# A change to a kernel

A Trainium2 kernel in raw Bass. Each change is traced through the code before it is run; then its result is given, and at the end why.

## The inputs

From the reference program:

~~~python
D_MODEL = 2048
BATCH = 1
SEQ = 256
DEPTH = 1
HEAD_DIM = 64
ATTN_HEADS = D_MODEL // 128
KV_HEADS = ATTN_HEADS // 4
Q_DIM = ATTN_HEADS * HEAD_DIM
KV_DIM = KV_HEADS * HEAD_DIM
WINDOW = 128
ATTN_BLOCK = 128
ROPE_THETA = 10000.0
D_INNER = D_MODEL
SSM_HEAD_DIM = 64
SSM_HEADS = D_INNER // SSM_HEAD_DIM
SSM_GROUPS = 4
D_STATE = 128
CONV_WIDTH = 4
CHUNK = 128
CONV_DIM = D_INNER + 2 * SSM_GROUPS * D_STATE
FFN_HIDDEN = -(-(8 * D_MODEL) // (3 * 256)) * 256
PLE_DIM = 256
IN_DIM = Q_DIM + 2 * KV_DIM + D_INNER + CONV_DIM + SSM_HEADS + 2 * D_MODEL
NORM_EPS = 1e-6
SSM_NORM_EPS = 1e-5
ATTN_WIDTH = D_MODEL // 2
N_Q_HEADS = ATTN_WIDTH // HEAD_DIM
N_KV_HEADS = N_Q_HEADS // 4
GQA_GROUP = N_Q_HEADS // N_KV_HEADS
N_BRANCH = 3
CMP_LEN = 32
CMP_STRIDE = 16
CMP_OVERLAP = CMP_LEN // CMP_STRIDE
SLC_LEN = 64
SLC_TOPK = 16
WINDOW_2 = 512
Q_BLOCK = 64
CONV_CHANNELS = D_MODEL - ATTN_WIDTH
CONV_TAPS = 31
D_MIX = ATTN_WIDTH + CONV_CHANNELS
FFN_CONV_TAPS = 3
def setup_inputs(seed=0):
    out = dict(first_inputs(seed))
    for name, value in second_inputs(seed + 1).items():
        if name != "x":
            out[name + "_2"] = value
    return out
def setup_inputs(seed=0):
    import zlib
    import numpy as np
    out = dict(_drawn_inputs(seed))
    spreads = {}
    factors = {'conv_b': 3.386,
     'd_skip': 3.203,
     'sinks': 7.612,
     'g_ple': 6.527,
     'mix_norm_g_2': 5.321,
     'cmp_pos_2': 2.846,
     'conv_b_2': 20.484,
     'conv_ln_g_2': 18.064,
     'conv_ln_b_2': 37.871,
     'ffn_norm_g_2': 3.89,
     'ffn_conv_b_2': 22.066,
     'final_norm_g_2': 22.075}
    for name, (base, spread) in spreads.items():
        noise = np.random.default_rng([zlib.crc32(name.encode()), seed]).standard_normal(out[name].shape)
        drawn = base * np.exp(spread * noise) if base else spread * noise
        out[name] = __import__('jax').numpy.asarray(drawn.astype(out[name].dtype))
    for name, factor in factors.items():
        out[name] = (out[name] * factor).astype(out[name].dtype)
    return out
~~~

## The kernel

This version passes the check below. Parts that the changes do not touch are left out, as marked.

~~~python
from collections import deque
import numpy as np
import concourse.bass as bass
from concourse import mybir
F32 = mybir.dt.float32
F32R = mybir.dt.float32r
I32 = mybir.dt.int32
ALU = mybir.AluOpType
ACT = mybir.ActivationFunctionType
AXX = mybir.AxisListType.X
ADD, SUB, MUL, MAX, MIN = ALU.add, ALU.subtract, ALU.mult, ALU.max, ALU.min
P = 128
T = 256
D = 2048
KD = D // P
FFN = 5632
NEG = -1e30
NSUB = 4
NRAW = 4
NHL = 5
LEAD = 4
AFTER_FULL = 2
HOLD = 2
# ... lines 24 to 30 stand in the diff
SSD = dict(xt=0, xd=0, bnc=0, st=1, ng0=2, stg=2, e0=3, ng1=3, mt0=4, e1=4, mt1=5, y0=5, yo0=5, ng2=6, e2=7, y1=7, yo1=7, mt2=7, ng3=7, e3=9, y2=9, yo2=10, mt3=10, y3=11, yo3=12)
SSD_END = max(SSD.values())
SSD_PE = sorted("y0 y1 y2 y3 xt st".split(), key=SSD.get)
SSD_D = sorted("yo0 yo1 yo2 yo3 xd mt0 mt1 mt2 mt3 ng0 ng1 ng2 ng3".split(), key=SSD.get)
SSD_A = sorted("bnc stg e0 e1 e2 e3".split(), key=SSD.get)
MIXER = 'a0 g0 m0 a1p m1p g1 a2 k0S k1pS g2 v0 a3p g3 q0S2 v1ph q1ph q2ph q3ph xCh yS'.split()
PARK_EVERY = 6
MATS = ["triu", "negT", "ident", "ones"]
VECS = [("g_mix", 16), ("cw", 96), ("cb", 24), ("g_ssd", 16), ("dsk", 16), ("g_ffn", 16), ("g_ple", 16),
        ("gm2", 16), ("cw2", 248), ("g_fin", 16), ("cb2", 8), ("lng", 8), ("lnb", 8), ("gf2", 16),
        ("fcw", 264), ("fcb", 88), ("gfin2", 16), ("invf", 1)]
VOFF = {}
_o = 0
for _n, _w in VECS:
    VOFF[_n] = (_o, _w)
    _o += _w
NVEC = _o
def _bucket(dist):
    n = np.maximum(dist, 0)
    nf = np.maximum(n, 1).astype(np.float32)
    large = 16 + (np.log(nf / np.float32(16)) / np.float32(np.log(8.0)) * np.float32(16)).astype(np.int32)
    return np.where(n < 16, n, np.minimum(large, 31))
_ends = [d for d in range(17, 257) if d == 256 or _bucket(np.array(d)) != _bucket(np.array(d - 1))]
RUNS = [(int(_bucket(np.array(a))), a, b - a) for a, b in zip([16] + _ends, _ends)]
N_LOOKUPS = len(RUNS) + 3
class Steps:
    def __init__(self, nc, name, *names):
        self.sem = nc.alloc_semaphore(name)
        self.n = len(names) or 1
        self.place = {s: j + 1 for j, s in enumerate(names)}
    def at(self, i, s=None):
# ... lines 62 to 68 stand in the diff
    def __init__(self, plan):
        self.plan, self.todo, self.live, self.width = plan, deque(), [], 1
    def extend(self, stages):
        self.todo.extend(stages)
    def step(self):
        while self.todo and len(self.live) < self.width:
            if isinstance(self.todo[0], int):
                if self.live:
                    break
                self.width = self.todo.popleft()
            else:
                name, i, phases = self.todo.popleft()
                self.live.append([name, i, deque(phases)])
        for stage in list(self.live):
            name, i, phases = stage
            if phases:
                ph = phases.popleft()
                if ph is not None:
                    self.plan.append((name, i, ph))
            else:
                self.live.remove(stage)
    def drain(self):
        while self.todo or self.live:
            self.step()
    def left(self, name, n):
        return not self.todo and all(x[0] == name and len(x[2]) <= n for x in self.live)
    def holds(self, name, i):
        return any(x[:2] == [name, i] for x in self.live) or any(
            not isinstance(x, int) and x[:2] == (name, i) for x in self.todo)
def stage(name, i, n, late=0, gaps=()):
    out = [None] * late
    for ph in range(n):
        out.append(ph)
        if ph in gaps:
            out.append(None)
    return (name, i, out)
class Unit:
    def __init__(self, w, row0, nk, c0, rhs, ev, i, nc=256, more=0, nat=False, gens=(), gens2=(), before=(), mid=(),
                 banks=(0, 1, 2), pace=1, hold=0, k0=0, mode="one", quick=False):
        self.w, self.row0, self.nk, self.c0, self.rhs, self.ev, self.i = w, row0, nk, c0, rhs, ev, i
        self.nc, self.nat, self.gens, self.gens2 = nc, nat, list(gens), list(gens2)
        self.mode, self.more = mode, more
        self.quick = quick
        self.ends = {"ev_pg": 5, "ev_z": 5, "ev_ga": 2}.get(ev, 1)
        self.before, self.mid, self.banks, self.pace, self.hold, self.k0 = before, mid, banks, pace, hold, k0
def attn1_stage(t, late):
    return stage("attn1", t, 4, late, (1, 2))
def attn2_stage(t, late):
    return stage("attn2", t, HEAD_END + 1, late)
def all_units():
    us = []
    add = lambda *p, **k: us.append(Unit(*p, **k))
    order = lambda i: "turn" if i else "joint"
    wide = (0, 1, 2, 3)
    for i in range(4):
        add("w_in", 0, 16, 256 * i, "U1", "ev_q", i, mode=order(i), mid=(("norm", 0, 0),) if i == 0 else (), hold=QHOLD if i == 0 else 0,
            banks=(3, 4) if i == 1 else (0, 1, 2),
            gens=([2, stage("rotary", 0, 3)] if i == 0 else []) + [("rope_q", i, [None] * (0 if i else 2) + [0, None, 1])])
    add("w_in", 0, 16, 1024, "U1", "ev_k", 0, mode="turn", gens2=[stage("full_u1", 0, 4)], gens=[("rope_k", 0, [0, None, 1, 2, None])])
    add("w_in", 0, 16, 1280, "U1", "ev_v", 0, nc=288, more=6656, nat=True, mode="nat",
        gens=[2] + [attn1_stage(t, LATE if t == 1 else 0) for t in range(8)] + [1, stage("cums", 0, 2)])
    for i in range(12):
        add("w_in", 0, 16, 3584 + 256 * i, "U1", "ev_xbc", i, mode="full" if i < FULL_XBC else "turn",
            gens2=([2] if i == 0 else []) + [stage("conv4", i, 5)] + ([stage("dt", 0, 2)] if i == 0 else [1] if i == 11 else []))
    for i in range(8):
        add("w_in", 0, 16, 6688 + 256 * i, "U1", "ev_ga", i, mode="turn", before=("side",) if i == 0 else (),
            gens=[stage("ssd", g, SSD_END + 1) for g in range(4)] if i == 0 else ())
        add("w_attn_br", 0, 8, 256 * i, "AT", "ev_oa", i, mode="turn")
# ... lines 137 to 163 left out
    for what in MIXER:
        name, i = what[0], int(what[1]) if what[1:2].isdigit() else 0
        opts = what[1:]
        k = dict(banks=(2, 0, 1) if three else (0, 1), before=())
# ... lines 168 to 224 left out
        u.bank, u.turn = b, (0, 1)
# ... lines 226 to 242 left out
    at, size = [], {}
# ... lines 244 to 248 left out
def make_plan(us):
# ... lines 250 to 274 left out
    def bank7_taken():
        for kind, t, ph in reversed(plan):
            if kind == "attn2" and t % 2:
                return any(ATTN2[a] <= ph < ATTN2[b] for a, b in BANK7)
# ... lines 279 to 284 left out
        p, after = divmod(s - quiet, PARK_EVERY)
# ... lines 286 to 336 left out
def hybrid_block_kernel(nc, a, out):
# ... lines 338 to 342 left out
    def place(name, shape, dt=F32, at=None):
# ... lines 344 to 349 left out
        return nc.alloc_sbuf_tensor_at(name, shape, dt, offset=at)
# ... lines 351 to 379 left out
    CBI = place("CBI", [P, 30, 16])
# ... lines 381 to 389 left out
    sc = at_big + 16384
    BCT = place("BCT", [P, 8, T], at=sc)
    COS = place("COS", [P, T], at=sc + 8192)
    SIN = place("SIN", [P, T], at=sc + 9216)
    MK1 = place("MK1", [P, 384], at=sc + 10240)
    SX1 = [place("SX1a", [P, 2, 384], at=sc + 12288), place("SX1b", [P, 2, 384], at=sc + 18432)]
    PT1 = [place("PT1a", [P, 2, 384], at=sc + 15360), place("PT1b", [P, 2, 384], at=sc + 21504)]
    RO = place("RO", [P, 2, 2, T], at=sc + 18432)
    RQ = [RO[:, 0, :, :], RO[:, 1, :, :]]
    PI = place("PI", [P, T], I32, at=sc + 22528)
    XD = place("XD", [P, 2, 512], at=sc + 8192)
    XDS = place("XDS", [P, 512], at=sc + 12288)
    STG = place("STG", [P, 512], at=sc + 14336)
    BNC = place("BNC", [P, 3, P], at=sc + 16384)
    DEC = [place(f"DEC{i}", [P, 4, P], at=sc + 17920 + 2048 * i) for i in range(2)]
    CXE = [place(f"CXE{i}", [P, 4, P], at=sc + 22016 + 2048 * i) for i in range(2)]
    ECS = place("ECS", [P, 4, P], at=sc + 26112)
# ... lines 407 to 409 left out
    Q2 = place("Q2", [P, 8, T], at=at_ch + 16384)
# ... lines 411 to 417 left out
    SCM = [place("SCMa", [P, 2, 2, 15], at=bg + 11520), place("SCMb", [P, 2, 2, 15], at=at_x + 6144)]
# ... lines 419 to 433 left out
    PS = nc.alloc_psum_tensor("PS", [P, 8, 512], F32)
# ... lines 435 to 535 left out
    a1_pe = [steps(f"attn1_pe{u}", "sc", "tr", "o") for u in range(2)]
    a1_d = [steps(f"attn1_d{u}", "n00", "n01", "n10", "n11", "es", "den", "rc") for u in range(2)]
    a1_a = [steps(f"attn1_a{u}", "e0", "e1", "e2", "e3", "es", "p0", "p1", "p2", "p3", "pt") for u in range(2)]
    dt_d, dt_a = steps("dt_d", "x0", "x1", *[f"s{n}" for n in range(2, 27)]), steps("dt_a")
    cum_pe, cum_d, cum_a = steps("cums_pe"), steps("cums_d", "ncs", "cst", "dse"), steps("cums_a")
    evx_d = steps("ev_xbc")
    c4_d = steps("conv4_d", *[f"k{k}m{m}" for k in range(4) for m in range(2)], "tc")
    c4_a = steps("conv4_a", "th", "out")
    ssd_pe = steps("ssd_pe", *[x for s in SSD_PE for x in ({"xt": ["xt", "bc"]}.get(s, [s]))])
    ssd_d = steps("ssd_d", *[x for s in SSD_D for x in (
        {"xd": ["xd0", "xd1", "xds"], "mt2": ["mt2", "cx2"], "mt3": ["mt3", "cx3"]}.get(s, [f"{s}0", f"{s}1"] if s[0] == "y" else [s]))])
    ssd_a = steps("ssd_a", *[x for s in SSD_A for x in (
        [s] if s in ("bnc", "stg") else [f"ex{s[1]}{i}" for i in range(4)] + ([f"ec{s[1]}"] if s[1] in "23" else []))])
    ga_d, ga_a, oa_d = steps("ga_d"), steps("ga_a"), steps("oa_d")
    z_d, z_a = steps("z_d", "z", "a", "tc"), steps("z_a")
    gs_d, gs_a = steps("gs_d"), steps("gs_a")
    os_d = steps("os_d", "a", "b", "c")
    h_d = steps("h_added", "near", "far")
    g1_d, g1_a, u1_d = steps("gate1_d", "z", "g"), steps("gate1_a"), steps("up1_d", "u", "m")
    pp_a = steps("ple_proj")
    pg_d, pg_a, sqb_a, sqb_d = steps("ple_d", "a", "c", "h"), steps("ple_a"), steps("final_squares", "m0", "m1"), steps(
        "final_squares_added")
    jn_pe, jn_d, jn_a = steps("join_pe"), steps("join_d", "rr", "ms", "eps", "rec", "ru"), steps("join_root")
    sh_d, rx_a = steps("scaled_h"), steps("rx_kept")
    ca_d, cg_d, cg_a = steps("conv_a_d"), steps("conv_gate_d", "a", "c", "z"), steps("conv_gate_a")
    cmp_d = steps("compress_in")
    cp_pe, cp_d, cp_a = steps("compress_pe", "w1", "w2"), steps("compress_d", "pb", "gt", "g", "half", "c0", "c1"), steps(
        "compress_a")
    k2_d, v2_a = steps("ev_k2"), steps("ev_v2", "c0", "c1")
    kd2_in = dma("k2_twice")
    q2_d = steps("ev_q2")
    gt_d, gt_a = steps("gate_d"), steps("gate_a", "c0", "c1", "tanh")
    cv_d = [steps(f"conv31_d{m}") for m in range(2)]
    scc_d = steps("conv_sums")
    cst_out, csb_in = dma("sums_by_head"), [dma("sums_lo"), dma("sums_hi")]
    x_again = dma("x_again")
    full_a = {"U1": steps("full_u1")}
    park_in, park_out, park_a, park_d = dma("park_raw"), dma("park_halves"), steps("park_hi"), steps("park_lo")
    LN_D = ["mean"] + [f"s{c}" for c in range(8)] + ["g0", "g1", "g2", "g3", "gg", "rs", "rec"]
    LN_D += [f"{s}{c}" for s in "mz" for c in range(8)]
    ln_pe, ln_d = steps("ln_pe", "sum", "q", "sp"), steps("ln_d", *LN_D)
    ln_a = steps("ln_a", *[f"a{c}" for c in range(8)], "root", *[f"{s}{c + i}" for c in range(0, 8, 2) for s in "ft" for i in range(2)])
    hg_d = steps("half_gains")
    a2_pe = [steps(f"attn2_pe{u}", "sc0", "cmp", "tr0", "o0", "sc1", "trc", "oc", "tr1", "o1") for u in range(2)]
    a2_d = [steps(f"attn2_d{u}", "n000", "n010", "n100", "n110", "cb0", "cb1", "cm", "cs0", "cs1", "cf", "rc0", "rg00",
                  "rg01", "cd", "cr", "cc", "cg0", "cg1", "cx0", "cx1", "n001", "n011", "n101", "n111", "rc1", "rg10",
                  "rg11") for u in range(2)]
    a2_a = [steps(f"attn2_a{u}", *[f"e0{i}" for i in range(4)], "ce", *[f"p0{i}" for i in range(4)], "pt0",
                  *[f"e1{i}" for i in range(4)], "ptc", *[f"p1{i}" for i in range(4)], "pt1") for u in range(2)]
    add_d = steps("conv_half_added")
    g2_d, g2_a, u2_d = steps("gate2_d", "z", *[f"t{k}{m}" for k in (1, 2) for m in range(2)], "g"), steps(
        "gate2_a", "t00", "t01", "th"), steps("up2_d", "z", *[f"t{k}{m}" for k in (1, 2) for m in range(2)], "m")
    u2_a = steps("up2_a", "t00", "t01")
    fin_d, gained, res_d = steps("fin_added", "near", "far"), steps("gained"), steps("result")
    EMPTIED = {"ev_h": (h_d, None), "ev_pp": (pp_a, None),
               "ev_ca": (ca_d, None), "ev_cg": (cg_d, "a"), "ev_cmp": (cmp_d, None), "ev_k2": (k2_d, None),
               "ev_v2": (v2_a, "c1"), "ev_xbc": (evx_d, None), "ev_q2": (q2_d, None), "ev_add": (add_d, None),
               "ev_fin": (fin_d, None)}
    ends = {(u.ev, u.i): u.end for u in units}
    def end_of(ev, i):
        return ends[ev, i]
    ln_after, attn2_after, odd, lnp = {}, {}, None, None
    for kind, i, ph in plan:
        if kind == "attn2" and i % 2:
            for part, _ in BANK7:
                if ATTN2[part] == ph:
                    odd = (i, part)
                    if lnp is not None:
                        attn2_after[odd], lnp = lnp, None
# ... lines 605 to 611 stand in the diff
        def load_x(i):
            src = a["xT"][512 * i:512 * (i + 1), :].rearrange("(t p) n -> p t n", p=P)
            e.dma_start(H[:, 4 * i:4 * i + 4, :], src).then_inc(x_in[i], 16)
        load_x(0)
        for kind, s, _ in plan:
            if kind == "load_w1":
                e.wait_ge(sub_done.sem, end_of("ev_u1", 21))
                e.dma_start(W1[s][:, :, :].rearrange("p l e -> p (l e)"), a["cmp_w1"][s]).then_inc(w1_in[s], 16)
            elif kind == "load_bias":
                e.wait_ge(query_out, 16 * 8)
                e.wait_ge(pg_d.sem, pg_d.at(7, "c"))
                e.dma_start(BM[:, :, :], bass.AP(by_query.tensor, 127, [[16 * 512 - 1, P], [512, 16], [1, T]])).then_inc(
                    bm_in, 16)
            elif kind == "park_in":
                if s:
                    e.wait_ge(park_out, 32 * s)
                else:
                    e.wait_ge(sub_done.sem, end_of("ev_h", 7))
                x = park_list[s]
                e.dma_start(PKR[:, :], a[units[subs[x][0]].w][w_at[x]:w_at[x] + P * words(x)].rearrange(
                    "(p f) -> p f", p=P)).then_inc(park_in, 16)
            if kind != "fetch":
                continue
            w = words(s)
            src = a[units[subs[s][0]].w][w_at[s]:w_at[s] + P * w].rearrange("(p f) -> p f", p=P)
            if s >= NRAW:
                if s - NRAW in split_no:
                    e.wait_ge(split_lo.sem, split_no[s - NRAW] + 1)
                elif s - NRAW in park_no:
                    e.wait_ge(raw_in[s % NRAW], landed[s - NRAW])
                else:
                    e.wait_ge(sub_done.sem, s - NRAW + 1)
            if s in park_no:
                j, p = ring_no[s], park_no[s]
                e.wait_ge(sub_done.sem, ring[j - NHL] + 1)
                if p == 0:
                    e.wait_ge(park_out, 32 * len(park_list))
                e.dma_start(f32(WH[j % NHL][:, :]), halves[p, 0]).then_inc(raw_in[s % NRAW], 16)
                e.dma_start(f32(WL[j % NHL][:, :]), halves[p, 1]).then_inc(raw_in[s % NRAW], 16)
                continue
            e.dma_start(RAW[s % NRAW][:, 0:w], src).then_inc(raw_in[s % NRAW], 16)
            if s < 3:
                load_x(s + 1)
        for i in range(8):
            e.wait_ge(res_d.sem, i + 1)
            e.dma_start(outv[:, 2 * i:2 * i + 2, :], H[:, 2 * i:2 * i + 2, :]).then_inc(stored, 16)
        e.wait_ge(stored, 8 * 16)
    def pool_program(e):
        for z in Z:
            e.memset(z[:, :, 0:30], 0.0).then_inc(pad.sem)
        e.memset(NEGT[:, :], NEG).then_inc(neg_made.sem)
        e.wait_ge(x_in[1], 16)
        e.dma_start(CV[:, 16:], a["vecs"][:, 16:]).then_inc(cv_in, 16)
        e.dma_start(PI[:, :], a["positions"].partition_broadcast(P)).then_inc(pos_in, 16)
        e.dma_start(M7[:, 0:2, :].rearrange("p a b -> p (a b)"), a["mats"][:, 0:2 * P]).then_inc(mats_in, 16)
        e.dma_start(M2[:, :, :].rearrange("p a b -> p (a b)"), a["mats"][:, 2 * P:]).then_inc(mats_in, 16)
        e.dma_start(ROW[:, :], a["rows"].partition_broadcast(P)).then_inc(row_in, 16)
        e.dma_start(MK1[:, :], a["mask1"]).then_inc(mask_in, 16)
        def lookup():
            rel = a["rel"].tensor
            e.wait_ge(neg_made.sem, 1)
            for j in range(2):
                e.dma_start(bass.AP(by_dist.tensor, 2048 * j, [[P, 16], [1, P]]), NEGT[:, :]).then_inc(dist_out, 16)
                e.dma_start(by_head[:, 256 + P * j:256 + P * (j + 1)], NEGT[:, :]).then_inc(head_out, 16)
            e.dma_start(by_dist[256:272, :], a["rel"][0:16, :]).then_inc(dist_out, 16)
            e.dma_start(by_head[:, 240:256], a["rel_near"]).then_inc(head_out, 16)
            for b, d0, n in RUNS:
# ... lines 679 to 717 left out
        def dup_k2(br, ph):
            if ph == 0:
                e.wait_ge(k2_d.sem, k2_d.at(br))
                if br == 0:
                    e.wait_ge(jn_d.sem, jn_d.at(0, "ms"))
                twice(KD2[:, br, :, :], kd2_in)
# ... lines 724 to 773 left out
        todo = dict(load_p=load_p, load_pos=load_pos, join=join, evac=evac, park=park)
# ... lines 775 to 780 left out
    def tensor_program(e):
        def mm(o, l, r, start=True, stop=True):
            return e.matmul(o, l, r, start=start, stop=stop, skip_group_check=True)
# ... lines 784 to 914 left out
        def attn1(t, ph):
            j, u, i = t // 2, t % 2, t // 2
            S0 = (3, 6)[u]
            if ph == 0:
# ... lines 919 to 924 left out
                for hh in range(2):
                    q, k = QT[hh * 64:hh * 64 + 64, t, :], KDU[hh * 64:hh * 64 + 64, j, :]
                    mm(PS[:, S0 + hh, 0:128], q[:, 0:128], k[:, 0:128])
                    tok = mm(PS[:, S0 + hh, 128:384], q[:, 128:256], k[:, 0:256])
                tok.then_inc(a1_pe[u].sem)
            elif ph == 2:
                e.wait_ge(a1_a[u].sem, a1_a[u].at(i, "p3"))
                for hh in range(2):
                    for c in range(3):
                        tok = e.transpose(PS[:, S0 + hh, c * 128:(c + 1) * 128],
# ... lines 935 to 1046 left out
                        tok = mm(PS[0:15, 5, c:c + 64], g, W2[:, 1, :])
                tok.then_inc(cp_pe.sem)
        def after_odd(p):
            if ln_after[p] is not None:
                t, part = ln_after[p]
                st, step = READ7[part]
                e.wait_ge(st.sem, st.at(t // 2, step))
        def ln(_, ph):
            o = PS[:, 7, 0:T]
            if ph == 0:
                e.wait_ge(scc_d.sem, 5)
                after_odd(0)
                mm(o, mat("ones"), SCC, True, False)
                for m in range(2):
                    e.wait_ge(cv_d[m].sem, 31 * 4)
                    tok = mm(o, mat("ones"), CC[6 + m][:, :], False, m == 1)
                tok.then_inc(ln_pe.sem)
            elif ph == 4:
                after_odd(4)
                e.wait_ge(ln_d.sem, ln_d.at(0, "gg"))
                for b in range(2):
                    tok = mm(o[:, b:b + 1], SQA[:, 0, b * P:(b + 1) * P], mat("ones")[:, 0:1], b == 0, b == 1)
                tok.then_inc(ln_pe.sem)
            elif ph == 6:
                after_odd(6)
                e.wait_ge(ln_d.sem, ln_d.at(0, "rec"))
                for b in range(2):
                    tok = mm(o[:, b * P:(b + 1) * P], RS2[:, b:b + 1].broadcast_to([P, P]), mat("ident"), b == 0, b == 1)
                tok.then_inc(ln_pe.sem)
        def attn2(t, ph):
            j, u, i = t // 2, t % 2, t // 2
            S0, OB, SX, PT, SC = (3, 6)[u], (5, 2)[u], SX2[u], PT2[u], SCM[u]
            pe, d, ac = a2_pe[u], a2_d[u], a2_a[u]
            def bank7(part):
                if (t, part) in attn2_after:
                    e.wait_ge(ln_d.sem, ln_d.at(0, LN_READ[attn2_after[t, part]]))
            def scores(br):
                for hh in range(2):
                    q, k = Q2[hh * 64:hh * 64 + 64, t, :], KD2[hh * 64:hh * 64 + 64, br, j, :]
                    mm(PS[:, S0 + hh, 0:128], q[:, 0:128], k[:, 0:128])
                    tok = mm(PS[:, S0 + hh, 128:384], q[:, 128:256], k[:, 0:256])
                tok.then_inc(pe.sem)
            def turn():
                for hh in range(2):
                    for c in range(3):
                        tok = e.transpose(PS[:, S0 + hh, c * 128:(c + 1) * 128], SX[:, hh, c * 128:(c + 1) * 128],
                                          mat("ident"))
                tok.then_inc(pe.sem)
            def values(br):
                v0, v1 = [VN2[:, br, c, j * 64:(j + 1) * 64] for c in range(2)]
                o = [PS[hh * 64:hh * 64 + 64, OB, :] for hh in range(2)]
                for hh in range(2):
                    mm(o[hh][:, 0:P], v0, PT[:, hh, 0:128], br == 0, br == 1)
                for hh in range(2):
                    mm(o[hh][:, P:2 * P], v0, PT[:, hh, 128:256], False, False)
                for hh in range(2):
                    tok = mm(o[hh][:, P:2 * P], v1, PT[:, hh, 256:384], False, br == 1)
                tok.then_inc(pe.sem)
            if ph == ATTN2["sc0"]:
                bank7("sc0")
                e.wait_ge(q2_d.sem, q2_d.at(t // 2))
                if t == 0:
                    e.wait_ge(kd2_in, 2 * 64)
                if i:
                    e.wait_ge(ac.sem, ac.at(i - 1, "pt1"))
                elif u:
                    e.wait_ge(nrm_d.sem, nrm_d.at(4, "ms"))
                else:
# ... lines 1115 to 1125 stand in the diff
                bank7("tr0")
                e.wait_ge(ac.sem, ac.at(i, "p03"))
                e.wait_ge(d.sem, d.at(i, "cb1"))
                turn()
            if ph == ATTN2["o0"]:
                e.wait_ge(ac.sem, ac.at(i, "pt0"))
                e.wait_ge(v2_a.sem, v2_a.at(0, "c1"))
                if i:
                    e.wait_ge(A["MXA"].lo_made.sem, t - 1)
                elif u:
                    emptied(held_bank[2])
                values(0)
            if ph == ATTN2["sc1"]:
                bank7("sc1")
                e.wait_ge(ac.sem, ac.at(i, "pt0"))
                scores(1)
            if ph == ATTN2["trc"]:
                bank7("trc")
                e.wait_ge(d.sem, d.at(i, "cx1"))
                e.wait_ge(d.sem, d.at(i, "n111"))
                for hh in range(2):
                    for b in range(2):
                        tok = e.transpose(PS[0:15, S0 + hh, b * P:(b + 1) * P], SC[:, hh, b, :], mat("ident"))
                tok.then_inc(pe.sem)
            if ph == ATTN2["oc"]:
                e.wait_ge(ac.sem, ac.at(i, "ptc"))
                for b in range(2):
                    for hh in range(2):
                        tok = mm(PS[hh * 64:hh * 64 + 64, OB, b * P:(b + 1) * P], VC[0:15, j * 64:(j + 1) * 64],
                                 PT[0:15, hh, b * P:(b + 1) * P], False, False)
                tok.then_inc(pe.sem)
            if ph == ATTN2["tr1"]:
                bank7("tr1")
                e.wait_ge(ac.sem, ac.at(i, "p13"))
                turn()
            if ph == ATTN2["o1"]:
                e.wait_ge(ac.sem, ac.at(i, "pt1"))
                values(1)
        todo = dict(sub=sub, norm=norm, attn1=attn1, cums=cums, ssd=ssd,
                    join=join, compress=compress, ln=ln, attn2=attn2)
        for kind, i, ph in plan:
            if kind in todo:
                todo[kind](i, ph)
        norm(6, 0)
    def scalar_program(e):
        def af(o, x, f, **k):
            return e.activation(o, x, f, **k)
        e.dma_start(CV[:, 0:16], a["vecs"][:, 0:16]).then_inc(g_in, 16)
        e.wait_ge(pad.sem, 1)
        af(SM[:, 0:1], Z[0][:, 0, 0:1], ACT.Copy)
        def split(s, _):
            w, j = words(s), ring_no[s]
            e.wait_ge(raw_in[s % NRAW], landed[s])
            if j >= NHL:
                e.wait_ge(sub_done.sem, ring[j - NHL] + 1)
            af(WH[j % NHL][:, 0:w], RAW[s % NRAW][:, 0:w], ACT.Copy).then_inc(split_hi.sem)
        def park(p, _):
            e.wait_ge(park_in, 16 * (p + 1))
            if p:
                e.wait_ge(park_out, 32 * p)
            af(PKH[:, :], PKR[:, :], ACT.Copy).then_inc(park_a.sem)
        def far_half(u, o):
            e.wait_ge(sub_done.sem, u.end)
            for m, x in far(u):
                tok = af(o[:, m], x, ACT.Copy)
            tok.then_inc(far_out.sem)
        def ev_q(n, u):
# ... lines 1193 to 1244 left out
        def attn1(t, ph):
            u, i = t % 2, t // 2
            SX, PT, NM, DEN, ES, RC = SX1[u], PT1[u], *(small(u, n) for n in range(4))
# ... lines 1248 to 1262 left out
            elif ph == 2:
                S0 = (3, 6)[u]
# ... lines 1265 to 1267 left out
                af(PT[:, :, :], PS[:, S0:S0 + 2, 0:384], ACT.Copy).then_inc(ac.sem)
# ... lines 1269 to 1481 left out
        def ev_v2(n, u):
            br = u.i
            e.wait_ge(jn_d.sem, jn_d.at(0, "ru"))
            e.wait_ge(sub_done.sem, u.end)
            if br == 0:
                e.wait_ge(cp_pe.sem, cp_pe.at(1, "w1"))
            for c in range(2):
                af(VN2[:, br, c, :], tokens(u, c, 0, T), ACT.Copy, scale=RU[:, T + c:T + c + 1]).then_inc(v2_a.sem)
            if br:
# ... lines 1491 to 1496 left out
        def attn2(t, ph):
            u, i = t % 2, t // 2
            S0, OB, SX, PT, SC = (3, 6)[u], (5, 2)[u], SX2[u], PT2[u], SCM[u]
            NM, DEN, RC = (small(u, n) for n in range(3))
            pe, d, ac = a2_pe[u], a2_d[u], a2_a[u]
            def exps(br):
                e.wait_ge(d.sem, d.at(i, f"n11{br}"))
# ... lines 1504 to 1507 left out
            def scale(br):
                e.wait_ge(d.sem, d.at(i, f"rg{br}1"))
# ... lines 1510 to 1513 left out
            def turned(br):
                e.wait_ge(pe.sem, pe.at(i, f"tr{br}"))
                if br:
                    e.wait_ge(pe.sem, pe.at(i, "oc"))
                elif i:
                    e.wait_ge(pe.sem, pe.at(i - 1, "o1"))
                else:
                    e.wait_ge(cp_pe.sem, cp_pe.at(1, "w1"))
                af(PT[:, :, :], PS[:, S0:S0 + 2, 0:384], ACT.Copy).then_inc(ac.sem)
            if ph == ATTN2["e0"]:
                exps(0)
            if ph == ATTN2["ce"]:
                e.wait_ge(d.sem, d.at(i, "cs1"))
                af(SC[:, :, :, :], SC[:, :, :, :], ACT.Exp).then_inc(ac.sem)
            if ph == ATTN2["p0"]:
                scale(0)
            if ph == ATTN2["t0"]:
                turned(0)
            if ph == ATTN2["e1"]:
                exps(1)
            if ph == ATTN2["tc"]:
                e.wait_ge(pe.sem, pe.at(i, "trc"))
                e.wait_ge(pe.sem, pe.at(i, "o0"))
                af(PT[0:15, :, 0:256], PS[0:15, S0:S0 + 2, 0:256], ACT.Copy).then_inc(ac.sem)
            if ph == ATTN2["p1"]:
                scale(1)
            if ph == ATTN2["t1"]:
                turned(1)
            if ph == ATTN2["out"]:
# ... lines 1543 to 1548 left out
                e.wait_ge(pe.sem, pe.at(i, "o1"))
# ... lines 1550 to 1631 left out
        ends_of_units = dict(ev_q=ev_q, ev_k=ev_k, ev_xbc=ev_xbc, ev_oa=ev_oa, ev_v=ev_v, ev_gs=ev_gs, ev_os=ev_os, ev_h=ev_h,
                             ev_g1=ev_g1, ev_u1=ev_u1, ev_pp=ev_pp, ev_cg=ev_cg, ev_v2=ev_v2,
                             ev_g2=ev_g2, ev_u2=ev_u2, ev_fin=ev_fin)
        def evac(n, ph):
            u = units[n]
            if u.ends > 1:
                dict(ev_pg=ev_pg, ev_z=ev_z, ev_ga=ev_ga)[u.ev](u, ph)
            elif u.ev in ends_of_units:
                ends_of_units[u.ev](n, u)
        todo = dict(split=split, seed=seed, norm=norm, sum_x=sum_x, rotary=rotary, dt=dt,
# ... lines 1642 to 1649 left out
    def vector_program(e):
        def tt(o, x, y, op):
            return e.tensor_tensor(o, x, y, op)
        def ts(o, x, s1, s2, o0, o1=None):
            if o1 is None:
                return e.tensor_scalar(o, x, s1, None, o0)
            return e.tensor_scalar(o, x, s1, s2, o0, o1)
        def stt(o, x, s, y, o0, o1):
            return e.scalar_tensor_tensor(out=o, in0=x, scalar=s, in1=y, op0=o0, op1=o1)
# ... lines 1659 to 1702 left out
        def rotary(_, ph):
            if ph == 0:
                e.wait_ge(cv_in, 16)
            ang, kk, r0 = RO[:, 0, 0, :], RO[:, 0, 1, :], RO[:, 1, 0, :]
# ... lines 1707 to 1719 left out
            elif ph == 1:
                src = ang
                for n, c in enumerate((c1, c2, c3, c4)):
                    e.wait_ge(rot_d.sem, 4 + n)
                    stt(r0, kk, -c, src, MUL, ADD).then_inc(rot_d.sem)
                    src = r0
                lim = 3.1415925
                e.wait_ge(rot_d.sem, 8)
                ts(r0, r0, lim, -lim, MIN, MAX).then_inc(rot_d.sem)
            else:
                e.wait_ge(rot_d.sem, 9)
                ts(kk, r0, -1.0, None, MUL).then_inc(rot_d.sem)
                e.wait_ge(rot_d.sem, 10)
                tt(kk, kk, r0, MAX).then_inc(rot_d.sem)
# ... lines 1734 to 1763 left out
        def attn1(t, ph):
            u, i = t % 2, t // 2
            S0 = (3, 6)[u]
            SX, NM, DEN, ES, RC = SX1[u], *(small(u, n) for n in range(4))
            pe, d, ac = a1_pe[u], a1_d[u], a1_a[u]
            if ph == 0:
# ... lines 1770 to 1775 left out
                e.wait_ge(pe.sem, pe.at(i, "sc"))
                for hh in range(2):
                    for b, c0, c1 in HALVES:
                        e.tensor_tensor_reduce(SX[:, hh, c0:c1], PS[:, S0 + hh, c0:c1], MK1[:, c0:c1], -1.0,
# ... lines 1780 to 1848 left out
        def conv4(i, ph):
# ... lines 1850 to 1861 left out
            for k in (2 * ph, 2 * ph + 1):
                for m in range(2):
                    c = 2 * i + m
                    x = z[:, m, 27 + k:27 + k + T]
                    if k == 0:
                        ts(TA[:, m, :], x, vec("cw", 4 * c), vec("cb", c), MUL, ADD).then_inc(c4_d.sem)
# ... lines 1868 to 2120 left out
        def ev_q2(n, u):
            e.wait_ge(sub_done.sem, u.end)
            stt(Q2[:, 2 * u.i:2 * u.i + 2, :], bank(u.bank), 0.125, two(RU[:, 0:T]), MUL, MUL).then_inc(q2_d.sem)
# ... lines 2124 to 2135 left out
                e.wait_ge(pad.sem, i + 1)
                if i == 0:
                    ts(vec("lng", 0, 16), vec("lng", 0, 16), 0.5, None, MUL).then_inc(hg_d.sem)
            for k in ks:
                for m in range(2):
                    c, st = 2 * i + m, cv_d[m].sem
                    x, o = z[:, m, k:k + T], CC[c][:, :]
                    if k == 0:
                        ts(o, x, vec("cw2", 31 * c), vec("cb2", c), MUL, ADD).then_inc(st)
                    else:
                        e.wait_ge(st, n0 + k)
                        stt(o, x, vec("cw2", 31 * c + k), o, MUL, ADD).then_inc(st)
        def scc(i):
            for m in range(2):
                c = 2 * i + m
                e.wait_ge(cv_d[m].sem, 31 * (i + 1))
                if c == 1:
                    e.wait_ge(nrm_pe.sem, 5)
                    tt(SCC, CC[0][:, :], CC[1][:, :], ADD).then_inc(scc_d.sem)
                elif c:
                    e.wait_ge(scc_d.sem, c - 1)
                    tt(SCC, SCC, CC[c][:, :], ADD).then_inc(scc_d.sem)
        def ln(_, ph):
            x, st = A["MXC"], ln_d.sem
            mean, rs = TA[:, 0, :], RS2
            done = lambda s: e.wait_ge(st, ln_d.at(0, s))
            if ph == 0:
                e.wait_ge(ln_pe.sem, ln_pe.at(0, "sum"))
                e.wait_ge(cg_d.sem, cg_d.at(3, "c"))
                ts(mean, PS[:, 7, 0:T], 1.0 / 1024, None, MUL).then_inc(st)
                done("mean")
                for c in range(8):
                    tt(CC[c][:, :], CC[c][:, :], mean, SUB).then_inc(st)
            elif ph in (2, 3):
                for g in (2 * ph - 4, 2 * ph - 3):
                    e.wait_ge(ln_a.sem, ln_a.at(0, f"a{2 * g + 1}"))
                    if g == 0:
                        e.tensor_copy(SQA[:, :, :], TB[:, :, :]).then_inc(st)
                    else:
                        done(f"g{g - 1}")
                        tt(SQA[:, :, :], SQA[:, :, :], (TB, TC)[g % 2][:, :, :], ADD).then_inc(st)
                if ph == 3:
                    done("g3")
                    tt(SQA[:, 0, :], SQA[:, 0, :], SQA[:, 1, :], ADD).then_inc(st)
            elif ph == 4:
                e.wait_ge(ln_pe.sem, ln_pe.at(0, "q"))
                ts(rs, PS[:, 7, 0:2], 1.0 / 1024, 1e-6, MUL, ADD).then_inc(st)
            elif ph == 5:
                e.wait_ge(ln_a.sem, ln_a.at(0, "root"))
                e.reciprocal(rs, rs).then_inc(st)
            elif ph == 6:
                e.wait_ge(ln_pe.sem, ln_pe.at(0, "sp"))
                for c in range(8):
                    tt(CC[c][:, :], CC[c][:, :], PS[:, 7, 0:T], MUL).then_inc(st)
            elif ph > 7:
                for i in (2 * (ph - 8), 2 * (ph - 8) + 1):
                    if i >= 2:
                        low(x, i - 2, TC[:, i % 2, :], 1.0)
                        e.wait_ge(x.lo_made.sem, i - 1)
                    else:
                        e.wait_ge(cg_d.sem, cg_d.at(3, "z"))
                    if i < 8:
                        e.wait_ge(ln_a.sem, ln_a.at(0, f"t{i}"))
                        stt(TC[:, i % 2, :], TB[:, i % 2, :], 1.0, CC[i][:, :], ADD, MUL).then_inc(st)
        def attn2(t, ph):
            u, i = t % 2, t // 2
            S0, OB, SX, SC = (3, 6)[u], (5, 2)[u], SX2[u], SCM[u]
            NM, DEN, RC = (small(u, n) for n in range(3))
# ... lines 2204 to 2210 stand in the diff
                    elif u:
                        e.wait_ge(jn_d.sem, jn_d.at(0, "ru"))
                        e.wait_ge(rx_a.sem, 1)
                    else:
                        e.wait_ge(bm_in, 16)
                        e.wait_ge(cbi_in, 15 * 16)
                for hh in range(2):
                    for b, c0, c1 in HALVES:
                        e.tensor_tensor_reduce(SX[:, hh, c0:c1], PS[:, S0 + hh, c0:c1],
                                               BM[:, 2 * t + hh, 128 - c0:256], -1.0, 3.0e38, ADD, MIN,
                                               NM[:, hh, b:b + 1]).then_inc(d.sem)
            def scale(br):
                e.wait_ge(ac.sem, ac.at(i, f"e{br}3"))
                e.reciprocal(RC, DEN).then_inc(d.sem)
                e.wait_ge(d.sem, d.at(i, f"rc{br}"))
                if br == 0:
                    e.wait_ge(gt_d.sem, gt_d.at(0))
                for hh in range(2):
                    tt(RC[:, hh, :], RC[:, hh, :], GAT[:, :, 3 * (2 * t + hh) + 1 + br], MUL).then_inc(d.sem)
            if ph == ATTN2["s0"]:
                scores(0)
            if ph == ATTN2["ca"]:
                cb = CBI[:, :, :].rearrange("p (b n) h -> p b n h", b=2)
                e.wait_ge(pe.sem, pe.at(i, "cmp"))
# ... lines 2235 to 2241 stand in the diff
                e.wait_ge(d.sem, d.at(i, "cm"))
                for hh in range(2):
                    x = SC[:, hh, :, :]
                    tt(x, x, tail(CM[:, hh, :], 15), SUB).then_inc(d.sem)
                e.wait_ge(d.sem, d.at(i, "cs1"))
                ts(CM, CM, -1e29, None, ALU.is_gt).then_inc(d.sem)
            if ph == ATTN2["r0"]:
                scale(0)
            if ph == ATTN2["cb"]:
                e.wait_ge(ac.sem, ac.at(i, "ce"))
                e.tensor_reduce(CD, SC[:, :, :, :], AXX, ADD).then_inc(d.sem)
                e.wait_ge(d.sem, d.at(i, "cd"))
                e.reciprocal(CR, CD).then_inc(d.sem)
                e.wait_ge(d.sem, d.at(i, "cr"))
                tt(CR, CR, CM, MUL).then_inc(d.sem)
                e.wait_ge(d.sem, d.at(i, "cc"))
                for hh in range(2):
                    tt(CR[:, hh, :], CR[:, hh, :], GAT[:, :, 3 * (2 * t + hh)], MUL).then_inc(d.sem)
                e.wait_ge(d.sem, d.at(i, "cg1"))
                for hh in range(2):
                    x = SC[:, hh, :, :]
                    tt(x, x, tail(CR[:, hh, :], 15), MUL).then_inc(d.sem)
            if ph == ATTN2["s1"]:
                scores(1)
            if ph == ATTN2["r1"]:
                scale(1)
            if ph == ATTN2["out"]:
                low(A["MXA"], t, PS[:, OB, 0:T], 1.0)
        def ev_add(n, u):
            h = H[:, 2 * u.i:2 * u.i + 2, :]
            e.wait_ge(rx_a.sem, 1)
            for k in (2 * u.i, 2 * u.i + 1):
                stt(H[:, k, :], H[:, k, :], vec("g_fin", k), RXK[:, :], MUL, MUL).then_inc(sh_d.sem)
            e.wait_ge(sh_d.sem, 2 * u.i + 2)
            e.wait_ge(sub_done.sem, u.end)
            tt(h, h, bank(u.bank), ADD).then_inc(add_d.sem)
        def conv_rest(z, o, col, st, i, first):
            for k in (1, 2):
                for m in range(2):
                    if k == 1:
                        e.wait_ge(first.sem, first.at(i, f"t0{m}"))
                    else:
                        e.wait_ge(st.sem, st.at(i, f"t1{m}"))
                    x = z[:, m, 28 + k:28 + k + T]
                    stt(o[:, m, :], x, vec("fcw", 3 * (col + m) + k), o[:, m, :], MUL, ADD).then_inc(st.sem)
        def ev_g2(n, u):
            i = u.i
            z = Z[0][:, :, 30:286]
            if i == 0:
                e.wait_ge(nrm_d.sem, nrm_d.at(5, "rn"))
            join_halves(u, z)
            tt(z, z, two(rb(0)), MUL).then_inc(g2_d.sem)
            conv_rest(Z[0], TA, 44 + 2 * i, g2_d, i, g2_a)
            e.wait_ge(g2_a.sem, g2_a.at(i, "th"))
            stt(TA[:, :, :], TB[:, :, :], 1.0, TA[:, :, :], ADD, MUL).then_inc(g2_d.sem)
        def ev_u2(n, u):
            i, x = u.i, A["G2"]
            z = Z[1][:, :, 30:286]
            join_halves(u, z)
            tt(z, z, two(rb(0)), MUL).then_inc(u2_d.sem)
            conv_rest(Z[1], TC, 2 * i, u2_d, i, u2_a)
            e.wait_ge(g2_d.sem, g2_d.at(i, "g"))
            e.wait_ge(u2_d.sem, u2_d.at(i, "t21"))
            tt(TC[:, :, :], TC[:, :, :], TA[:, :, :], MUL).then_inc(u2_d.sem)
            for k in (2 * i, 2 * i + 1):
                low(x, k, TC[:, k - 2 * i, :], 0.5, k % 22)
        def ev_fin(n, u):
            i = u.i
# ... lines 2310 to 2325 left out
        ends_of_units = dict(ev_q=ev_q, ev_k=ev_k, ev_v=ev_v, ev_xbc=ev_xbc, ev_oa=ev_oa,
# ... lines 2327 to 2329 left out
        def evac(n, ph):
            u = units[n]
            if u.ends > 1:
                dict(ev_pg=ev_pg, ev_z=ev_z, ev_ga=ev_ga)[u.ev](u, ph)
            elif u.ev in ends_of_units:
                ends_of_units[u.ev](n, u)
        todo = dict(split=split, park=park, seed=seed, norm=norm, sum_x=sum_x, rotary=rotary, rope_q=rope_q,
# ... lines 2337 to 2388 left out
def _stream(x):
    us = all_units()
    subs = pieces(us)
    at, size = weight_places(us, subs)
    flat = {w: np.empty(s, np.float32) for w, s in size.items()}
    for (n, ms, k, c), o in zip(subs, at):
        u = us[n]
        c0, nc = (u.c0, u.nc) if len(ms) == 2 else (u.c0 + ms[0] * P, P)
        r0 = u.row0 + k * P
        rows = x[u.w][0][r0:r0 + c * P]
# ... lines 2399 to 2403 left out
def kernel(**inputs):
# ... lines 2405 to 2409 left out
    parts = dict(
        g_mix=_cols(x["g_mix"][0]), cw=_taps(x["conv_w"][0]), cb=_cols(x["conv_b"][0]), g_ssd=_cols(x["g_ssd"][0]),
# ... lines 2412 to 2442 left out
~~~

## The check

Each version is built for the chip and then run in the instruction-level simulator with its race detector on. The run must end, and the outputs must be finite and agree with the reference within bounds. A version can fail by a data race, a semaphore race, a deadlock, NaN or inf, wrong values, a read of memory that it has not written, or a refusal by the build. The simulator fills memory that was never written with NaN and refuses most reads of bytes that still belong to an earlier tile.

## Change 1, to the kernel above

~~~diff
--- before.py
+++ after.py
@@ -24,7 +24,7 @@
 LATE = 3
 FULL_XBC = 7
 ZSIDE = 4
-ATTN2 = dict(sc0=0, cmp=2, tr0=5, o0=6, sc1=7, trc=10, oc=12, tr1=12, o1=14, s0=0, ca=2, r0=2, cb=5, s1=7, r1=9,
+ATTN2 = dict(sc0=0, cmp=0, tr0=5, o0=6, sc1=7, trc=10, oc=12, tr1=12, o1=14, s0=0, ca=0, r0=2, cb=5, s1=7, r1=9,
              out=14, e0=2, ce=3, p0=3, t0=5, e1=9, tc=10, p1=10, t1=12)
 HEAD_END = ATTN2["out"]
 QHOLD = 3
@@ -62,7 +62,7 @@
         return i * self.n + (self.place[s] if s is not None else self.n)
 BOTH = (0, 1, 2, 3, 4, 5)
 BY_TOKEN = (0, 4)
-BANK7 = (("sc0", "s0"), ("cmp", "ca"), ("tr0", "t0"), ("sc1", "s1"), ("trc", "tc"), ("tr1", "t1"))
+BANK7 = (("sc0", "ca"), ("tr0", "t0"), ("sc1", "s1"), ("trc", "tc"), ("tr1", "t1"))
 LN_END = 13
 LN_BANK = (0, 4, 6)
 class Lane:
@@ -605,7 +605,7 @@
         elif kind == "ln" and ph in LN_BANK:
             ln_after[ph], lnp = odd, ph
     RS2 = TA[:, 1, 0:2]
-    READ7 = {"sc0": (a2_d[1], "n110"), "cmp": (a2_d[1], "cb1"), "tr0": (a2_a[1], "pt0"), "sc1": (a2_d[1], "n111"),
+    READ7 = {"sc0": (a2_d[1], "cb1"), "tr0": (a2_a[1], "pt0"), "sc1": (a2_d[1], "n111"),
              "trc": (a2_a[1], "ptc"), "tr1": (a2_a[1], "pt1")}
     LN_READ = {0: "mean", 4: "rs", 6: "m7"}
     def sync_program(e):
@@ -1115,11 +1115,9 @@
                     e.wait_ge(cp_d.sem, cp_d.at(1, "gt"))
                 scores(0)
             if ph == ATTN2["cmp"]:
-                bank7("cmp")
-                e.wait_ge(d.sem, d.at(i, "n110"))
                 for b in range(2):
                     for hh in range(2):
-                        tok = mm(PS[:, S0 + hh, b * 15:(b + 1) * 15], Q2[hh * 64:hh * 64 + 64, t, b * P:(b + 1) * P],
+                        tok = mm(PS[:, S0 + hh, 384 + b * 15:384 + (b + 1) * 15], Q2[hh * 64:hh * 64 + 64, t, b * P:(b + 1) * P],
                                  KDC[hh * 64:hh * 64 + 64, j, :])
                 tok.then_inc(pe.sem)
             if ph == ATTN2["tr0"]:
@@ -2204,7 +2202,7 @@
             CM, CD, CR = (smallc(u, n) for n in range(3))
             pe, d, ac = a2_pe[u], a2_d[u], a2_a[u]
             def scores(br):
-                e.wait_ge(pe.sem, pe.at(i, f"sc{br}"))
+                e.wait_ge(pe.sem, pe.at(i, "sc1" if br else "cmp"))
                 if br == 0:
                     if i:
                         e.wait_ge(pe.sem, pe.at(i - 1, "tr1"))
@@ -2235,7 +2233,7 @@
                 if i:
                     e.wait_ge(pe.sem, pe.at(i - 1, "trc"))
                 for hh in range(2):
-                    tt(SC[:, hh, :, :], PS[:, S0 + hh, 0:30].rearrange("p (b n) -> p b n", b=2),
+                    tt(SC[:, hh, :, :], PS[:, S0 + hh, 384:414].rearrange("p (b n) -> p b n", b=2),
                        cb[:, :, :, 2 * t + hh], ADD).then_inc(d.sem)
                 e.wait_ge(d.sem, d.at(i, "cb1"))
                 e.tensor_reduce(CM, SC[:, :, :, :], AXX, MAX).then_inc(d.sem)
~~~

### Trace

1. The diff by hunks.
- Hunk 1: `cmp` and `ca` in `ATTN2` move from phase 2 to phase 0, on PE and DVE.
- Hunk 2: `BANK7` drops the pairs (sc0, s0) and (cmp, ca) for one pair (sc0, ca).
- Hunk 3: `READ7["sc0"]` becomes `cb1` in place of `n110`; the `cmp` key goes.
- Hunk 4: PE `cmp` loses `bank7("cmp")` and the wait for `n110`; its output moves from columns 0:30 to 384:414 of banks S0 and S0+1 (3,4 or 6,7).
- Hunk 5: DVE `scores(0)` waits for `cmp` in place of `sc0`.
- Hunk 6: DVE `ca` reads columns 384:414.

2. Step numbering. `a2_pe` has nine names, starting sc0=1, cmp=2, tr0=3. In PE `attn2` the `if` for sc0 stands before the one for cmp, so phase 0 issues them in that order, and no other head of the same parity increments between. `a2_d` has n000..n110 = 1..4, cb0, cb1 = 5, 6, cm = 7, cs0, cs1 = 8, 9, cf = 10, rc0 = 11. On DVE phase 0 runs s0 (four increments), then ca (six), and r0 follows at phase 2. In phase 2 the old order was ca before r0, so the sequence is the same. `a2_a` is not touched. The numbers hold for i=0, for i=1 (offsets 9 and 27) and for i=3.

3. Extents. A bank holds 512 fp32 columns. With b=0,1 the output is 384:399 and 399:414, inside one bank. Scores use 0:384, so nothing overlaps. DVE reads `384:414` rearranged as b=2, n=15, matching both the PE layout and the cb view. One PSUM input and one SBUF input on `tensor_tensor` is legal.

4. Do the compressed-score matmuls spoil the scores in the same bank? `mm` defaults to start=True. The Trainium skill's PSUM page says such a matmul clears written-bits over the whole 2 KiB bank, but not data. The two score matmuls per bank are complete single groups, so nothing later accumulates on them. Later `tr0`, `sc1` and `trc` overwrite rather than add. Values survive.

5. Does DVE read banks 3,4 while PE is still writing cmp there? That would be the bank conflict. `scores(0)` now has `e.wait_ge(pe.sem, pe.at(i, "sc1" if br else "cmp"))`; for i=0 this is 2, put on the last of the four cmp matmuls. PE matmuls complete in program order, so the score matmuls are done too. For br=1 the name is `sc1`, as before. No PE write into those banks comes between cmp and tr0 for this head. Columns being disjoint would not have been enough, but the wait is.

6. Next PE write: `tr0` waits for `p03` and `cb1`. DVE's last PSUM read in ca is cb1 (6), after n110 (4). Both read sets are therefore finished. The cmp output itself for i≥1 follows sc0's `ac.at(i - 1, "pt1")`, the last ACT read of S0 banks by the earlier head; the earlier cb1 was already awaited before that head's tr0. With step 5, this closes the removed `n110` wait as far as PSUM goes.

7. The removed `n110` wait also carried an ordering from DVE's earlier work. Which inputs of cmp lean on it? Q2 is covered by `q2_d.at(t // 2)` in sc0. KDC is the suspect: its writer is in lines left out. The printed wait for t=0 is `cp_d.at(1, "gt")`. With six names pb, gt, g, half, c0, c1 that is 6+2=8. The V matmul `mm(PS[0:15, 5, c:c + 64], g, W2[:, 1, :])` shows index 1 of W2 used for values, so keys should be index 0, whose c0 and c1 are counts 5 and 6. A count of 8 on one engine's in-order increments covers both. If KDC were written at index 1's c0/c1 (11, 12) the wait would be short, but the printed lines point to index 0. For t≥1 PE has already passed t=0's wait in its own program, which covers t=1 as well, although that head takes the `nrm_d` branch. The writer itself stays unseen; this is the remaining doubt.

8. Bank 7 and `ln`. Odd heads have S0=6, so hh=1 lies in bank 7, and `ln` writes bank 7 columns 0:256. Suppose `ln` phase 0 falls after head 3's phase 0 and before its phase 5. Then `odd` is (3, "sc0"), and `after_odd` waits for `a2_d[1]` at i=1, `cb1`: 27+6=33. This covers both reads, n110 at 31 included. Had the table kept n110, ca would have been exposed. In the other direction `bank7("sc0")` waits for the `ln` reader before sc0, and cmp follows at once in the same phase with no plan entry between. The old `bank7("cmp")` has nothing left to guard.

9. `bank7_taken` evaluates `ATTN2[a] <= ph < ATTN2[b]`. The new pair gives 0 <= ph < 0, empty; the two old pairs gave 0..0 and 2..2, also empty. The other pairs 5/5, 7/7, 10/10, 12/12 are unchanged, so this predicate gives the same answer. Names still used as keys, `sc0, tr0, sc1, trc, tr1`, are all in `READ7`; nothing looks up `READ7["cmp"]`.

10. Could the earlier waits make a cycle? PE phase 0 now waits on no `a2_d` count of its own head. DVE s0 waits on cmp, which PE reaches straight after sc0. If `ln` on PE waits for cb1, DVE reaches cb1 in the earlier plan entry, and ca's waits are cmp and `pe.at(i - 1, "trc")`, from an already issued phase 10 of the previous head. No loop appears.

11. SC is written two phases sooner. For i≥1, PE read SC in trc of i-1, awaited by ca; ACT's exp of i-1 was awaited by the DVE `ce` wait. For i=0, u=0, SCM[0] is at bg+11520. `turned` guards PT with `cp_pe.at(1, "w1")`, suggesting that an operand of the w1 matmuls lies there. The `gt` result on which sc0 waits presumably follows that w1, so the earlier write would still come after it. For u=1, SCM[1] at at_x+6144 is written after s0's waits for `ru` and `rx_a`. Other tenants of those bytes are in omitted lines.

12. CM is written sooner too. Its last use for i-1, the `cc` multiply, was awaited through `cg1` by DVE itself. CBI still follows the `cbi_in` wait of head 0's s0, issued immediately before ca. ACT's e0 at phase 2 still waits n110 and ce waits cs1 (9), both now earlier.

13. Weighing. PSUM columns, counts, bank 7 and cycles close on printed lines. The riskiest new access is PE's read of KDC without the DVE wait, closed by `e.wait_ge(cp_d.sem, cp_d.at(1, "gt"))` under the step order; next comes the early first write of SC. No fault follows from the printed code, so the forecast is that the version passes.

Verdict before the run: it passes the check (chance of passing: 85 in 100).

### Result

The version passed the check. It also gave the right result on a Trainium2 chip.

## Why change 1 passed

A near version failed with a data race:

~~~text
PsumBankConflict: PSUM bank conflict (core 0): DVE READ(PS) and the earlier PE WRITE(PS) both use PSUM bank 3, partitions 0-31, and nothing orders them: the earlier instruction is PE instruction #10298 and engine DVE is only synchronized with PE instructions through #10295.
Prior Instruction I-24662 :  PE Matmult out=[dt.float32@PS_set+1935:[[4096, 128], [1, 15]]] in=[dt.float32@KDC_120_set:[[60, 64], [1, 15]], dt.float32@Q2_116_set+128:[[2048, 64], [1, 128]]] start_tensor_calc=True stop_tensor_calc=True tile_size=(64, 128) tile_position=(0, 0) 
[cut]
~~~

From that version to this one:

~~~diff
--- before.py
+++ after.py
@@ -25,5 +25,5 @@
 FULL_XBC = 7
 ZSIDE = 4
-ATTN2 = dict(sc0=0, cmp=0, tr0=5, o0=6, sc1=7, trc=10, oc=12, tr1=12, o1=14, s0=0, ca=2, r0=2, cb=5, s1=7, r1=9,
+ATTN2 = dict(sc0=0, cmp=0, tr0=5, o0=6, sc1=7, trc=10, oc=12, tr1=12, o1=14, s0=0, ca=0, r0=2, cb=5, s1=7, r1=9,
              out=14, e0=2, ce=3, p0=3, t0=5, e1=9, tc=10, p1=10, t1=12)
 HEAD_END = ATTN2["out"]
@@ -63,5 +63,5 @@
 BOTH = (0, 1, 2, 3, 4, 5)
 BY_TOKEN = (0, 4)
-BANK7 = (("sc0", "s0"), ("tr0", "t0"), ("sc1", "s1"), ("trc", "tc"), ("tr1", "t1"))
+BANK7 = (("sc0", "ca"), ("tr0", "t0"), ("sc1", "s1"), ("trc", "tc"), ("tr1", "t1"))
 LN_END = 13
 LN_BANK = (0, 4, 6)
@@ -606,5 +606,5 @@
             ln_after[ph], lnp = odd, ph
     RS2 = TA[:, 1, 0:2]
-    READ7 = {"sc0": (a2_d[1], "n110"), "cmp": (a2_d[1], "cb1"), "tr0": (a2_a[1], "pt0"), "sc1": (a2_d[1], "n111"),
+    READ7 = {"sc0": (a2_d[1], "cb1"), "tr0": (a2_a[1], "pt0"), "sc1": (a2_d[1], "n111"),
              "trc": (a2_a[1], "ptc"), "tr1": (a2_a[1], "pt1")}
     LN_READ = {0: "mean", 4: "rs", 6: "m7"}
@@ -1116,6 +1116,4 @@
                 scores(0)
             if ph == ATTN2["cmp"]:
-                if i:
-                    e.wait_ge(d.sem, d.at(i - 1, "cb1"))
                 for b in range(2):
                     for hh in range(2):
@@ -2205,5 +2203,5 @@
             pe, d, ac = a2_pe[u], a2_d[u], a2_a[u]
             def scores(br):
-                e.wait_ge(pe.sem, pe.at(i, f"sc{br}"))
+                e.wait_ge(pe.sem, pe.at(i, "sc1" if br else "cmp"))
                 if br == 0:
                     if i:
~~~

The easiest place to break was DVE's `scores(0)`. The four `cmp` matmuls now follow `sc0` directly in phase 0 and write columns 384:414 of the very banks whose columns 0:384 `scores(0)` reads. Disjoint columns do not help: the PSUM skill page counts a collision by bank and quadrant.

In the near version DVE waited `e.wait_ge(pe.sem, pe.at(i, f"sc{br}"))`, which leaves `cmp` still in flight. The message fits. PE #10298 writes `PS_set+1935`, and 1935 = 3 × 512 + 399, which is bank 3, column 399: the `b=1`, `hh=0` matmul of `cmp`. DVE was synchronized only through #10295. #10295 is likely the last `sc0` matmul, with #10298 the third `cmp` matmul after it. The DVE read is likely the `tensor_tensor_reduce` in `scores(0)`, since the visible text does not name it.

This version waits `"sc1" if br else "cmp"`, the increment on the last `cmp` matmul, before either DVE read. The skill page says matmuls complete in program order, so that one count covers `sc0` too. The next PE write, `tr0`, still waits for `cb1`. For bank 7, `READ7["sc0"]` now names `cb1`, the later read. In the original kernel `cmp` waited for `n110`, which kept it behind the score reads.

The trace in hindsight. The forecast was right. Step 5 decided it: it found the bank conflict that the near version hit and closed it with the wait on `cmp`. One remark in step 12 is false, without effect on the verdict: it says that `n110` and `cs1` both come earlier now. Only `cs1` moved, with `ca`, from phase 2 to phase 0; `n110` belongs to `s0`, which was in phase 0 before and now also waits for `cmp`. Recounted: `cb1` = 6, `n110` = 4, `cp_d.at(1, "gt")` = 8, and head 3 waits for 27 + 6 = 33. Step 7, on the writer of KDC, and step 11, on the earlier tenants of SCM, rested on left-out lines and inference ("presumably"). The pass settles both for the simulator's race detector. The chip run shows a right result, but does not prove every ordering.

To carry over. When a PE write is moved early into spare columns of a PSUM bank that another engine reads, check that the reader's first wait covers the last matmul into that bank, not just the matmul that made the columns it reads. Where one table entry then guards both reads, check that it names the later one.
